# A change to a kernel

A Trainium2 kernel in raw Bass. Each change is traced through the code before it is run; then its result is given, and at the end why.

## The inputs

From the reference program:

~~~python
D_MODEL = 1024
BATCH = 1
SEQ = 512
DEPTH = 1
CHUNK = 64
Q_BLOCK = 128
POOL_WIDTH = D_MODEL // 2
POOL_WINDOWS = (2, 4, 8, 16)
N_POOL_GROUPS = len(POOL_WINDOWS)
POOL_GROUP = POOL_WIDTH // N_POOL_GROUPS
SB_HEAD_DIM = 64
SB_HEADS = (D_MODEL // 2) // SB_HEAD_DIM
SB_WIDTH = SB_HEADS * SB_HEAD_DIM
IN_WIDTH = POOL_WIDTH + 3 * SB_WIDTH
N_BRANCHES = 2
D_FF = 4 * D_MODEL
RMS_EPS = 1e-6
DEPTH_2 = 2
N_META = 16
N_A_LAYERS = DEPTH_2 // 2
N_B_LAYERS = DEPTH_2 - N_A_LAYERS
NORM_EPS = 1e-6
GDN_QK_HEADS = 8
GDN_V_HEADS = 16
GDN_DK = 128
GDN_DV = 128
GDN_CONV = 4
GDN_CHUNK = 64
GDN_QK_W = GDN_QK_HEADS * GDN_DK
GDN_V_W = GDN_V_HEADS * GDN_DV
GDN_CONV_W = 2 * GDN_QK_W + GDN_V_W
GDN_IN_W = GDN_CONV_W + GDN_V_W + 2 * GDN_V_HEADS
MLA_HEADS = 16
MLA_NOPE = 128
MLA_ROPE = 64
MLA_V = 128
MLA_Q_RANK = 256
MLA_KV_RANK = 128
MLA_QK = MLA_NOPE + MLA_ROPE
MLA_V_W = MLA_HEADS * MLA_V
MLA_IN_W = MLA_Q_RANK + MLA_V_W
ROPE_THETA = 10000.0
def setup_inputs(seed=0):
    out = dict(first_inputs(seed))
    for name, value in second_inputs(seed + 1).items():
        if name != "x":
            out[name + "_2"] = value
    return out
def setup_inputs(seed=0):
    import zlib
    import numpy as np
    out = dict(_drawn_inputs(seed))
    spreads = {}
    factors = {'pool_scale': 3.732,
     'b_gate': 8.0,
     'g_post_mix': 3.021,
     'g_pre_mlp': 3.278,
     'g_post_mlp': 3.426,
     'pre_norm_2': 2.696,
     'post_norm_2': 3.822,
     'gdn_out_norm_2': 5.064,
     'kv_norm_2': 5.725,
     'kv_latent_norm_2': 5.904,
     'mla_q_latent_norm_2': 8.0}
    for name, (base, spread) in spreads.items():
        noise = np.random.default_rng([zlib.crc32(name.encode()), seed]).standard_normal(out[name].shape)
        drawn = base * np.exp(spread * noise) if base else spread * noise
        out[name] = __import__('jax').numpy.asarray(drawn.astype(out[name].dtype))
    for name, factor in factors.items():
        out[name] = (out[name] * factor).astype(out[name].dtype)
    return out
~~~

## The kernel

This version passes the check below. Parts that the changes do not touch are left out, as marked.

~~~python
import concourse.bass as bass
import numpy as np
from concourse import mybir
from contextlib import ExitStack
F32 = mybir.dt.float32
FR = mybir.dt.float32r
BF16 = mybir.dt.bfloat16
ALU = mybir.AluOpType
ACT = mybir.ActivationFunctionType
AX = mybir.AxisListType
P = 128
D = 1024
KT = D // P
SEQ, META = 512, 16
T = META + SEQ
HALF = T // 2
PW = KT * P
RING = 4
AHEAD = 2
# ... lines 20 to 25 stand in the diff
P_GATE = P_PAIR + 16
P_BR = P_GATE + 12
P_OUT = P_BR + 8
P_FF = P_OUT + 8
P_GDN = P_FF + 64
P_KV = P_GDN + 64
P_MLA = P_KV + 5
PANELS = P_MLA + 48
STREAM = PANELS + AHEAD
NAMES = ("g_pre_mix", "pool_scale", "b_gate", "g_post_mix", "g_pre_mlp", "g_post_mlp",
         "pre_norm_0", "post_norm_0", "pre_norm_1", "post_norm_1", "kv_norm",
         "kv_latent_norm", "q_latent_norm", "out_norm", "eps", "inverse")
# ... lines 38 to 50 left out
def tokens(c):
    return (0, META) if c == 0 else (META + P * (c - 1), P)
def two(ap):
    return ap.rearrange("p (a b) -> p a b", a=2)
def build(nc, A, out):
    ctx = ExitStack()
    with ctx:
# ... lines 58 to 67 left out
        small = sb("small", 768)
        with nc.sbuf_tensor("wp_s", [P, 1024], FR) as wpt:
            wp_s = wpt[:].rearrange("p (h n) -> p h n", h=2)
        qs_f = sb("qs_f", 1024)
# ... lines 72 to 74 left out
        HS = sb("h_split", 2 * KT * T, FR)[:].rearrange("p (h k t) -> p h k t", h=2, k=KT)
        sm = sb("sm", 6 * CHUNKS * 16)[:].rearrange("p (a c n) -> p a c n", a=6, c=CHUNKS)
        smg = sb("smg", 6 * CHUNKS * HG)[:].rearrange("p (a c n) -> p a c n", a=6, c=CHUNKS)
# ... lines 78 to 80 left out
        F = sb("work", 9408)
        with nc.sbuf_tensor("y_split", [P, 2 * KT * T], FR) as yt:
            Y = yt[:].rearrange("p (h k t) -> p h k t", h=2, k=KT)
        OV = sb("ov", 2 * KT * T)
        with nc.sbuf_tensor("aux", [P, 3200], FR) as AUX:
            pass
        AX2 = sb("aux_f", 3200)
# ... lines 88 to 90 left out
        PS = ctx.enter_context(nc.psum_tensor("ps", [P, 8, 512], F32))
        def acc2(b):
            return PS[:, b:b + 2, 0:HALF]
# ... lines 94 to 122 left out
        QKV = F[:, KT * T:2 * KT * T].rearrange("p (k t) -> p k t", k=KT)
        xp = (OV[:, 0:3 + T], OV[:, 532:532 + 3 + T])
        cv = (OV[:, 1064:1064 + T], OV[:, 1592:1592 + T])
        ee = (OV[:, 2120:2120 + T], OV[:, 2648:2648 + T])
        l2s = (OV[:, 3176:3176 + T], OV[:, 3704:3704 + T])
        l2r = (OV[:, 4232:4232 + T], OV[:, 4760:4760 + T])
        def quad(t, at):
            return t[:, at:at + 512].rearrange("p (h n) -> p h n", h=HG)
        M = [quad(OV, 512 * c) for c in range(CHUNKS)]
        TN = [quad(OV, 2560 + 512 * c) for c in range(CHUNKS)]
        AT = [quad(OV, 5120 + 512 * c) for c in range(CHUNKS)]
        U = [quad(AX2, 512 * c) for c in range(CHUNKS)]
        S = quad(OV, 7680)
        E = quad(F, 8448)
# ... lines 137 to 143 stand in the diff
        VT = OV[:, 4224:4224 + 5 * 512].rearrange("p (c n) -> p c n", c=CHUNKS)
        PR = (OV[:, 0:T], OV[:, T:2 * T])
        PT = tuple(OV[:, 1100 + 640 * i:1740 + 640 * i].rearrange("p (c n) -> p c n", c=CHUNKS)
                   for i in range(2))
        rt = (OV[:, 2400:2400 + T], OV[:, 2930:2930 + T])
        rk = (OV[:, 3600:3600 + T], OV[:, 5000:5000 + T])
        ckv = AUX[:, 0:2 * T].rearrange("p (h t) -> p h t", h=2)
        cq = AUX[:, 2 * T:2 * T + 4 * SEQ].rearrange("p (h k t) -> p h k t", h=2, k=2)
        ba_e = OV[:, 3200:3440].rearrange("p (a c n) -> p a c n", a=3, c=CHUNKS)
        al_e = OV[:, 3440:3456]
        zm = (OV[:, 7000:7512], OV[:, 7512:8024])
        sems = {}
        def sem(name):
            if name not in sems:
                sems[name] = ctx.enter_context(nc.semaphore(name))
            return sems[name]
        landed = [sem(f"landed{i}") for i in range(RING)]
        hi_ready = sem("hi_ready")
        lo_ready = sem("lo_ready")
        used = sem("panel_used")
        def mat(i, n=P):
            return mats[0:n, i, 0:n]
        def col(name, i=0, n=P):
            return cols[0:n, COL[name] + i:COL[name] + i + 1]
        def turn(p, i, length):
            return p if i is None else p + i * length
        def split_high(act, p, i=None, length=0):
            s = p % RING
            rounds = 16 * (p // RING + 1)
            act.wait_ge(landed[s], rounds if i is None else rounds + i * (16 * length // RING))
            if p >= RING:
                act.wait_ge(used, turn(p - RING + 1, i, length))
            act.activation(wsp[:, s, 0, :], raw[:, s, :], ACT.Copy).then_inc(hi_ready, 1)
        def split_low(pool, p, i=None, length=0):
            s = p % RING
            pool.wait_ge(hi_ready, turn(p + 1, i, length))
            pool.tensor_tensor(wsp[:, s, 1, :], raw[:, s, :], wsp[:, s, 0, :].bitcast(F32),
                               ALU.subtract).then_inc(lo_ready, 1)
        def mm3(pe, o, wh, wl, xh, xl, start, stop):
            pe.matmul(o, wh, xh, start=start, stop=False)
            pe.matmul(o, wh, xl, start=False, stop=False)
            return pe.matmul(o, wl, xh, start=False, stop=stop)
# ... lines 186 to 190 left out
        def panel(p, kt):
            s = p % RING
            c = slice(kt * P, (kt + 1) * P)
            return wsp[:, s, 0, c], wsp[:, s, 1, c]
        def tile_512(pe, p, b, x, i=None, length=0, x_ready=None, signal=True):
            pe.wait_ge(lo_ready, turn(p + 1, i, length))
# ... lines 197 to 201 left out
            last.then_inc(used, 1)
        def tile_T(pe, p, b, x, i=None, length=0, x_ready=None):
            pe.wait_ge(lo_ready, turn(p + 1, i, length))
            for kt in range(KT):
                if x_ready is not None:
                    pe.wait_ge(*split_ready(x_ready, kt + 1))
                last = mm3t(pe, b, *panel(p, kt), x, kt, kt == 0, kt == KT - 1)
            last.then_inc(used, 1)
# ... lines 210 to 218 left out
        def norm_squares(act, tag, src, N, ready=None):
            for kt in range(KT):
                if ready is not None:
                    act.wait_ge(*ready(kt))
                if kt >= 2:
                    act.wait_ge(sem("norm_sum"), nth(tag, max(1, kt - 2), KT - 1))
                act.activation(N["sq"][kt % 2], src(kt), ACT.Square).then_inc(sem("norm_sq"), 1)
        def norm_sum(dve, tag, N):
            for kt in range(1, KT):
                dve.wait_ge(sem("norm_sq"), nth(tag, kt + 1))
                if kt > 1:
                    dve.wait_ge(sem("norm_sum"), nth(tag, kt - 1, KT - 1))
                dve.tensor_tensor(N["sum"], N["sq"][0] if kt == 1 else N["sum"], N["sq"][kt % 2],
                                  ALU.add).then_inc(sem("norm_sum"), 1)
        def norm_mean(pe, tag, N, wide, b=4, m=MEAN_D):
            pe.wait_ge(sem("norm_sum"), nth(tag, KT - 1, KT - 1))
# ... lines 235 to 240 left out
        def norm_rsqrt(act, tag, N, wide, b=4):
# ... lines 242 to 244 left out
            act.activation(dst, src, ACT.Ln, bias=col("eps")).then_inc(sem("norm_ln"), 1)
            act.wait_ge(sem("norm_ln"), nth(tag, 1, 1))
            act.activation(N["rs"], N["rs"], ACT.Exp, scale=-0.5).then_inc(sem("norm_rs"), 1)
# ... lines 248 to 281 left out
        def nth_z(g, t):
            return gst(g, 12, 16 + 8 + t + 1)
        def nth_mz(g, t):
            return gst(g, 4, 16 + 48 + t + 1)
        def clamp(dve, count, buf):
            dve.wait_ge(sem("sig_exp"), count)
            dve.tensor_scalar(buf, buf, BIG, None, ALU.min).then_inc(sem("sig_min"), 1)
        def sigmoid(act, count, buf, out_ap):
            act.wait_ge(sem("sig_min"), count)
            act.activation(buf, buf, ACT.Ln, bias=1.0).then_inc(sem("sig_ln"), 1)
            act.wait_ge(sem("sig_ln"), count)
            act.activation(out_ap, buf, ACT.Exp, scale=-1.0).then_inc(sem("sigmoid"), 1)
# ... lines 294 to 300 left out
        def gst(i, n, k):
            return i * n + k
# ... lines 303 to 367 left out
        def _(act):
# ... lines 369 to 397 left out
            with act.Fori(0, 4) as i:
# ... lines 399 to 408 left out
                   .then_inc(sem("sig_exp"), 1)
                sigmoid(act, i + 1, ge[0], gates[:, bass.ds(i, 1), :].rearrange("p a t -> p (a t)"))
                for j in range(2):
# ... lines 412 to 428 left out
                    for k in range(4):
                        st = 3 - k
                        act.wait_ge(sem("att_tri"), gst(i, 8, 4 * j + k + 1))
                        act.activation(aprob[:, TRI_OFF[st]:TRI_OFF[st] + SEQ - P * st],
                                       PS[:, 4 + st, P * st:SEQ], ACT.Exp).then_inc(sem("att_p"), 1)
                act.wait_ge(sem("att_pv"), gst(i, 2, 2))
                act.activation(Y[:, 0, bass.ds(4 + i, 1), REAL].rearrange("p a t -> p (a t)"),
                               PS[:, 3, :], ACT.Copy).then_inc(sem("o_hi"), 1)
            with act.Fori(0, 3) as i:
                for j in range(4):
                    b = j % 2
                    split_high(act, P_GATE + AHEAD + j, i, 4)
                    act.wait_ge(used, turn(P_GATE + j + 1, i, 4))
                    act.activation(ge[b], PS[:, b, :], ACT.Exp, scale=-1.0, bias=negb[:, bass.ds(4 + 4 * i + j, 1)])\
                       .then_inc(sem("sig_exp"), 1)
                    sigmoid(act, gst(i, 4, 4 + j + 1), ge[b],
                            gates[:, bass.ds(4 + 4 * i + j, 1), :].rearrange("p a t -> p (a t)"))
            with act.Fori(0, 2) as i:
                for j in range(4):
                    split_high(act, P_BR + AHEAD + j, i, 4)
                    act.wait_ge(sem("br_sum"), gst(i, 4, j + 1))
                    act.activation(HS[:, 0, bass.ds(4 * i + j, 1), REAL].rearrange("p a t -> p (a t)"),
                                   br_a[j % 2], ACT.Copy).then_inc(sem("br_hi"), 1)
# ... lines 452 to 459 left out
            with act.Fori(0, 4) as r:
                for m in range(8):
# ... lines 462 to 464 left out
                    act.wait_ge(used, turn(P_FF + m + 1, r, 16))
# ... lines 466 to 469 left out
                    act.activation(Y[:, 0, m, REAL], relu[b], ACT.Square).then_inc(sem("ff_hi"), 1)
# ... lines 471 to 479 left out
            act.activation(ba_e[:, 0, :, :], PS[:, 6, 0:160].rearrange("p (c n) -> p c n", c=CHUNKS)[:, :, 0:16],
                           ACT.Exp, scale=-1.0).then_inc(sem("ba_act"), 1)
            act.activation(al_e, rows_ab[:, 0:16], ACT.Exp).then_inc(sem("ba_act"), 1)
# ... lines 483 to 485 left out
            act.activation(ba_e[:, 2, :, :], ba_e[:, 2, :, :], ACT.Exp, scale=-1.0).then_inc(sem("ba_act"), 1)
            act.wait_ge(sem("ba_act"), 4)
            act.activation(ba_e[:, 2, :, :], ba_e[:, 2, :, :], ACT.Ln, bias=1.0).then_inc(sem("ba_act"), 1)
            act.wait_ge(sem("ba_pe"), 2)
            gcp = PS[:, 6, 0:160].rearrange("p (c a n) -> p c a n", c=CHUNKS, a=2)
            act.activation(sm[:, 2, :, :], gcp[:, :, 0, :], ACT.Copy).then_inc(sem("ba_act"), 1)
            act.activation(sm[:, 5, :, :], gcp[:, :, 1, :], ACT.Exp).then_inc(sem("ba_act"), 1)
            act.wait_ge(sem("ba_act"), 7)
            act.activation(sm[:, 3, :, :], sm[:, 2, :, :], ACT.Exp).then_inc(sem("ba_act"), 1)
            act.wait_ge(sem("ba_dve"), 7)
            act.activation(sm[:, 4, :, :], sm[:, 4, :, :], ACT.Exp).then_inc(sem("ba_act"), 1)
            with act.Fori(0, NG) as g:
                def lnexp(t):
                    sigmoid(act, nth_conv(g, t), ee[t % 2], ee[t % 2])
                for t in range(8):
                    split_high(act, P_GDN + AHEAD + t, g, 16)
                    act.wait_ge(used, turn(P_GDN + t + 1, g, 16))
# ... lines 503 to 511 left out
                    act.activation(ee[t % 2], cv[t % 2], ACT.Exp, scale=-1.0).then_inc(sem("sig_exp"), 1)
                lnexp(7)
                for t in range(4):
# ... lines 515 to 518 left out
                    act.activation(l2s[t % 2], QKV[:, t, :], ACT.Square).then_inc(sem("l2_sq"), 1)
# ... lines 520 to 525 left out
                    act.activation(l2r[t % 2], l2r[t % 2], ACT.Exp, scale=-0.5).then_inc(sem("l2_rs"), 1)
                for c in range(CHUNKS):
# ... lines 528 to 533 left out
                    act.activation(e, e, ACT.Exp, scale=-1.0).then_inc(sem("g_e"), 1)
                for s, (l, c) in enumerate(STEPS):
                    n = tokens(c)[1]
                    act.wait_ge(sem("g_q"), gst(g, NS, s + 1))
                    if s >= 2:
                        act.wait_ge(sem("g_d2"), gst(g, NS, s - 1))
                    rows = n // 2 if l == LEVELS - 1 else n
                    start = n // 2 if l == LEVELS - 1 else 0
# ... lines 542 to 584 stand in the diff
            norm_squares(act, "n4", lambda k: X[:, k, :], N2, ready=lambda k: added("nC", k + 1))
            norm_rsqrt(act, "n4", N2, True)
            norm_high(act, "n4", N2, hs(ALL))
            split_high(act, P_KV + AHEAD)
            act.wait_ge(used, P_KV + 1)
            act.activation(two(N2["sq"][0]), acc2(0), ACT.Square).then_inc(sem("lat_act"), 1)
            act.wait_ge(sem("lat_pe"), 1)
            act.activation(two(rt[0]), acc2(6), ACT.Ln, bias=col("eps")).then_inc(sem("lat_act"), 1)
            act.wait_ge(sem("lat_act"), 2)
            act.activation(rt[0], rt[0], ACT.Exp, scale=-0.5).then_inc(sem("lat_act"), 1)
            act.wait_ge(sem("lat_dve"), 1)
            act.activation(ckv[:, 0, :], rt[1], ACT.Copy).then_inc(sem("lat_act"), 1)
            split_high(act, P_KV + AHEAD + 1)
            split_high(act, P_KV + AHEAD + 2)
            act.wait_ge(used, P_KV + 3)
            norm_high(act, "n5", N2, hs(ALL))
            for t in range(2):
                split_high(act, P_KV + AHEAD + 3 + t)
                act.wait_ge(used, P_KV + 3 + t + 1)
                act.activation(N2r["sq"][t], PS[:, t, :], ACT.Square).then_inc(sem("lat_act"), 1)
            act.wait_ge(sem("lat_pe"), 2)
            act.activation(N2r["rs"], PS[:, 4, :], ACT.Ln, bias=col("eps")).then_inc(sem("lat_act"), 1)
            act.wait_ge(sem("lat_act"), 7)
            act.activation(N2r["rs"], N2r["rs"], ACT.Exp, scale=-0.5).then_inc(sem("lat_act"), 1)
            for t in range(2):
                act.wait_ge(sem("lat_dve"), 6 + 2 * t)
                act.activation(cq[:, 0, t, :], N2r["tmp"][t], ACT.Copy).then_inc(sem("lat_act"), 1)
            SCALE = float(192 ** -0.5)
            with act.Fori(0, NG) as g:
                split_high(act, P_MLA + AHEAD, g, 12)
                act.wait_ge(sem("m_kn"), g + 1)
                for h in range(HG):
                    act.activation(two(KN[:, h, :]), acc2(2 * h), ACT.Copy).then_inc(sem("kn_ev"), 1)
                split_high(act, P_MLA + AHEAD + 1, g, 12)
                act.wait_ge(used, turn(P_MLA + 2, g, 12))
# ... lines 620 to 650 left out
                for t in range(4):
                    split_high(act, P_MLA + AHEAD + 3 + t, g, 12)
                    c = gst(g, 4, t + 1)
                    act.wait_ge(used, turn(P_MLA + 3 + t + 1, g, 12))
                    if t >= 2:
                        act.wait_ge(sem("z_lo"), gst(g, 4, 16 + t - 1))
                    act.activation(zm[t % 2], PS[:, t % 2, :], ACT.Exp, scale=-1.0).then_inc(sem("sig_exp"), 1)
                    sigmoid(act, nth_mz(g, t), zm[t % 2], zm[t % 2])
                    act.wait_ge(sem("z_y"), 16 + c)
                    act.activation(Y[:, 0, t, REAL], zm[t % 2], ACT.Copy).then_inc(sem("z_hi"), 1)
# ... lines 661 to 665 left out
        def _(dve):
            def heads(ap, n, w):
                return ap.unsqueeze(2).to_broadcast([n, HG, w])
            def mat_h(i, n):
                return mats[0:n, i, 0:n].unsqueeze(1).to_broadcast([n, HG, n])
            def pairs(ap, n, w):
                return ap.unsqueeze(2).to_broadcast([n, 2, 2, w])
            def by_pair(ap):
                return ap.rearrange("p (a b) n -> p a b n", a=2)
            def bank(b, n, w, parts=HG):
                return PS[0:n, b, 0:parts * P].rearrange("p (h n) -> p h n", h=parts)[:, :, 0:w]
# ... lines 677 to 685 left out
            dve.tensor_tensor(wba_s[:, 1, :, :], wba_raw.rearrange("p (k n) -> p k n", k=KT),
                              wba_s[:, 0, :, :].bitcast(F32), ALU.subtract).then_inc(sem("wp_lo"), 1)
# ... lines 688 to 724 left out
            with dve.Fori(0, 4) as i:
# ... lines 726 to 742 left out
                dve.tensor_tensor(Y[:, 1, bass.ds(4 + i, 1), REAL].rearrange("p a t -> p (a t)"), PS[:, 3, :],
                                  Y[:, 0, bass.ds(4 + i, 1), REAL].rearrange("p a t -> p (a t)").bitcast(F32),
                                  ALU.subtract).then_inc(sem("o_lo"), 1)
# ... lines 746 to 748 left out
            dve.wait_ge(sem("sigmoid"), 16)
            with dve.Fori(0, 2) as i:
                for j in range(4):
# ... lines 752 to 754 left out
                    dve.wait_ge(used, turn(P_BR + j + 1, i, 4))
                    dve.tensor_tensor(br_a[b], PS[:, 2 * b, :], gate(0), ALU.mult).then_inc(sem("br_t"), 1)
# ... lines 757 to 760 left out
                    dve.tensor_tensor(br_a[b], br_a[b], br_b[b], ALU.add).then_inc(sem("br_sum"), 1)
# ... lines 762 to 766 left out
            with dve.Fori(0, 2) as i:
                for j in range(4):
                    dve.wait_ge(used, turn(P_OUT + j + 1, i, 4))
# ... lines 770 to 777 left out
            with dve.Fori(0, 4) as r:
                for m in range(8):
                    b, c = m % 2, gst(r, 8, m + 1)
                    dve.wait_ge(sem("ff_relu"), c)
                    dve.tensor_tensor(relu2[b], relu[b], relu[b], ALU.mult).then_inc(sem("ff_sq"), 1)
# ... lines 783 to 786 left out
                for m in range(8):
                    dve.wait_ge(used, turn(P_FF + 8 + m + 1, r, 16))
# ... lines 789 to 799 left out
            dve.tensor_tensor(ba_e[:, 1, :, :], ba[:, :, 16:32], dt_row, ALU.add).then_inc(sem("ba_dve"), 1)
            dve.tensor_scalar(ba_e[:, 0, :, :], ba_e[:, 0, :, :], 1.0, None, ALU.add).then_inc(sem("ba_dve"), 1)
# ... lines 802 to 805 left out
            dve.scalar_tensor_tensor(out=ba_e[:, 1, :, :], in0=ba_e[:, 1, :, :], scalar=0.0,
                                     in1=ba_e[:, 2, :, :], op0=ALU.max, op1=ALU.add).then_inc(sem("ba_dve"), 1)
            dve.wait_ge(sem("ba_dve"), 4)
            dve.wait_ge(sem("ba_act"), 2)
            dve.tensor_tensor(ba_e[:, 1, :, :], ba_e[:, 1, :, :],
                              al_e.unsqueeze(1).to_broadcast([P, CHUNKS, 16]), ALU.mult).then_inc(sem("ba_dve"), 1)
            dve.wait_ge(sem("ba_dve"), 5)
            dve.tensor_scalar(sm[:, 1, :, :], ba_e[:, 1, :, :], -1.0, None, ALU.mult).then_inc(sem("ba_dve"), 1)
# ... lines 814 to 818 left out
            dve.tensor_tensor(sm[:, 3, :, :], sm[:, 3, :, :], sm[:, 0, :, :], ALU.mult).then_inc(sem("ba_dve"), 1)
# ... lines 820 to 823 left out
            with dve.Fori(0, NG) as g:
# ... lines 825 to 832 left out
                def gated(t):
                    dve.wait_ge(sem("sigmoid"), nth_conv(g, t))
                    dve.tensor_tensor(QKV[:, t, :], cv[t % 2], ee[t % 2], ALU.mult).then_inc(sem("g_act"), 1)
                for t in range(8):
# ... lines 837 to 842 left out
                    for k in range(1, 4):
                        dve.wait_ge(sem("g_taps"), gst(g, 24, 3 * t + k))
                        dve.scalar_tensor_tensor(out=y, in0=x[:, k:k + T], scalar=cwg[:, 4 * t + k:4 * t + k + 1],
                                                 in1=y, op0=ALU.mult, op1=ALU.add)\
                           .then_inc(sem("g_taps") if k < 3 else sem("g_conv"), 1)
                    if t:
                        gated(t - 1)
                    clamp(dve, nth_conv(g, t), ee[t % 2])
                gated(7)
                for t in range(4):
                    dve.wait_ge(sem("l2_rs"), gst(g, 4, t + 1))
                    dve.wait_ge(sem("g_act"), gst(g, 8, 8))
# ... lines 855 to 861 stand in the diff
                    e = E[0:n, :, 0:n]
                    dve.wait_ge(sem("g_gr"), at)
                    if c:
                        dve.wait_ge(sem("g_at2"), at - 1)
                    dve.tensor_tensor(e, bank(4, n, n), heads(smg[0:n, 2, c, :], n, n), ALU.subtract)\
                       .then_inc(sem("g_d"), 1)
                    dve.wait_ge(sem("g_kk"), at)
                    dve.wait_ge(sem("g_e"), at)
                    kk = bank(5, n, n)
                    m, a = M[c][0:n, :, 0:n], AT[c][0:n, :, 0:n]
                    dve.tensor_tensor(by_pair(m), pairs(kk[:, 0:2, :], n, n), by_pair(e), ALU.mult)\
                       .then_inc(sem("g_m1"), 1)
                    dve.tensor_tensor(by_pair(a), pairs(kk[:, 2:4, :], n, n), by_pair(e), ALU.mult)\
# ... lines 875 to 878 left out
                    dve.tensor_tensor(a, a, mat_h(TRI_U, n), ALU.mult).then_inc(sem("g_at2"), 1)
# ... lines 880 to 889 left out
                for s in range(NS + 1):
                    if s < NS:
# ... lines 892 to 900 left out
                        u = joined(U[c][0:rows, :, 0:n], l, 1)
                        dve.tensor_tensor(u, u, joined(bank(2 + s % 2, rows, n), l, 1), ALU.subtract)\
                           .then_inc(sem("g_u"), 1)
                    if s - 1 in TURNED:
                        k = TURNED.index(s - 1)
                        l, c = STEPS[s - 1]
                        n = tokens(c)[1]
                        dve.wait_ge(sem("g_tr"), gst(g, NT, k + 1))
                        if k == 0:
# ... lines 910 to 961 stand in the diff
                    dve.wait_ge(sem("g_add"), gst(g, 8, m + 1))
                    dve.tensor_tensor(two(accT[:, m, :]), two(accT[:, m, :]), acc2(2 * (m % 2)), ALU.add)\
                       .then_inc(sem("g_add"), 1)
            norm_sum(dve, "nC", N2)
            norm_add(dve, "nC", lambda k: accT[:, k, :], "post_norm_0", N2, ALL)
            norm_sum(dve, "n4", N2)
            norm_apply(dve, "n4", lambda k: X[:, k, :], "kv_norm", N2, hs(ALL))
            dve.wait_ge(sem("lat_act"), 3)
            dve.scalar_tensor_tensor(out=two(rt[1]), in0=acc2(0), scalar=col("kv_latent_norm"), in1=two(rt[0]),
                                     op0=ALU.mult, op1=ALU.mult).then_inc(sem("lat_dve"), 1)
            dve.wait_ge(sem("lat_act"), 4)
            dve.tensor_tensor(ckv[:, 1, :], rt[1], ckv[:, 0, :].bitcast(F32), ALU.subtract)\
               .then_inc(sem("lat_dve"), 1)
            dve.wait_ge(used, P_KV + 3)
            dve.tensor_tensor(two(rk[0]), acc2(2), two(rope[:, 0, :]), ALU.mult).then_inc(sem("lat_dve"), 1)
            dve.tensor_tensor(two(rk[1]), acc2(4), two(rope[:, 1, :]), ALU.mult).then_inc(sem("lat_dve"), 1)
            dve.wait_ge(sem("lat_dve"), 4)
            dve.tensor_tensor(krope, rk[0], rk[1], ALU.add).then_inc(sem("lat_dve"), 1)
            norm_apply(dve, "n5", lambda k: X[:, k, :], "pre_norm_1", N2, hs(ALL), need="n4")
            for t in range(2):
                dve.wait_ge(sem("lat_act"), 8)
                dve.scalar_tensor_tensor(out=N2r["tmp"][t], in0=PS[:, t, :], scalar=col("q_latent_norm", t),
                                         in1=N2r["rs"], op0=ALU.mult, op1=ALU.mult).then_inc(sem("lat_dve"), 1)
# ... lines 985 to 989 left out
            with dve.Fori(0, NG) as g:
                dve.wait_ge(used, turn(P_MLA + 1, g, 12))
# ... lines 992 to 994 left out
                dve.wait_ge(used, turn(P_MLA + 3, g, 12))
# ... lines 996 to 1032 left out
                for t in range(4):
                    b, c = t % 2, gst(g, 4, t + 1)
                    clamp(dve, nth_mz(g, t), zm[b])
                    dve.wait_ge(sem("sigmoid"), nth_mz(g, t))
                    dve.tensor_tensor(zm[b], PS[:, b, :], zm[b], ALU.mult).then_inc(sem("z_silu"), 1)
                    dve.wait_ge(sem("z_silu"), 16 + c)
                    if t == 0:
                        dve.wait_ge(sem("m_oev"), gst(g, 16, 16))
                    dve.tensor_tensor(zm[b], QN[:, t, :], zm[b], ALU.mult).then_inc(sem("z_y"), 1)
                    dve.wait_ge(sem("z_hi"), 16 + c)
                    dve.tensor_tensor(Y[:, 1, t, REAL], zm[b], Y[:, 0, t, REAL].bitcast(F32), ALU.subtract)\
                       .then_inc(sem("z_lo"), 1)
                for m in range(8):
                    if m % 2 == 0:
                        dve.wait_ge(used, turn(P_MLA + 7 + m // 2 + 1, g, 12))
# ... lines 1048 to 1053 left out
        def _(pe):
            def quads(b, h, n, w):
                return PS[0:n, b, h * P:h * P + w]
# ... lines 1057 to 1118 left out
                    pe.wait_ge(sem("sig_exp"), gst(i, 4, 4 + j - 1))
                    tile_512(pe, P_GATE + j, j % 2, HS, i, 4)
            pe.wait_ge(sem("sig_exp"), 16)
# ... lines 1122 to 1167 left out
            with pe.Fori(0, NG) as g:
# ... lines 1169 to 1184 left out
                def decay_rows(b, c):
                    n = tokens(c)[1]
                    for h in range(HG):
                        last = pe.matmul(quads(b, h, P, n), smg[0:n, 1, c, h:h + 1].to_broadcast([n, P]),
                                         mat(TRI_U, n), start=True, stop=True)
                    return last
                for c in range(CHUNKS):
# ... lines 1192 to 1195 left out
                    decay_rows(4, c).then_inc(sem("g_gr"), 1)
# ... lines 1197 to 1245 left out
                for s, (l, c) in enumerate(STEPS):
# ... lines 1247 to 1256 left out
                    for h in range(HG):
                        last = pe.matmul(PS[first, s % 2, h * P + second.start:h * P + n],
                                         CL[s % 2][second, h, first], U[c][second, h, second],
                                         start=True, stop=True)
                    last.then_inc(sem("g_q"), 1)
                    if s:
                        join(s - 1)
                    if s - 2 in TURNED:
                        turn_u(s - 2)
                join(NS - 1)
                pe.wait_ge(sem("g_u"), gst(g, NS, NS))
                def norm_o(c):
# ... lines 1269 to 1330 stand in the diff
                        m = 2 * t + half
# ... lines 1332 to 1337 stand in the diff
            norm_mean(pe, "nC", N2, True)
            norm_mean(pe, "n4", N2, True)
            tile_T(pe, P_KV, 0, HS, x_ready="n4")
            pe.wait_ge(sem("lat_act"), 1)
            for a in range(2):
                last = pe.matmul(PS[:, 6 + a, 0:HALF], mat(MEAN_128), N2["sq"][0][:, a * HALF:(a + 1) * HALF],
                                 start=True, stop=True)
            last.then_inc(sem("lat_pe"), 1)
            pe.wait_ge(sem("norm_rs"), nth("n4", 1, 1))
            for t in range(2):
                tile_T(pe, P_KV + 1 + t, 2 + 2 * t, HS)
# ... lines 1349 to 1357 left out
            with pe.Fori(0, NG) as g:
                pe.wait_ge(sem("m_add"), gst(g, 8, 8))
                pe.wait_ge(lo_ready, turn(P_MLA + 1, g, 12))
# ... lines 1361 to 1372 left out
                last.then_inc(used, 1)
                for q in range(2):
                    pe.wait_ge(lo_ready, turn(P_MLA + 1 + q + 1, g, 12))
# ... lines 1376 to 1385 left out
                    last.then_inc(used, 1)
# ... lines 1387 to 1429 left out
                for t in range(4):
                    if t >= 2:
                        pe.wait_ge(sem("z_silu"), gst(g, 4, 16 + t - 1))
                    tile_512(pe, P_MLA + 3 + t, t % 2, HS, g, 12)
                pe.wait_ge(sem("z_lo"), gst(g, 4, 16 + 4))
                for t in range(4):
                    pe.wait_ge(lo_ready, turn(P_MLA + 7 + t + 1, g, 12))
# ... lines 1437 to 1443 left out
                    last.then_inc(used, 1)
                pe.wait_ge(lo_ready, turn(P_MLA + 12, g, 12))
                pe.wait_ge(sem("m_add"), gst(g, 8, 8 + 8))
                pe.matmul(PS[:, 7, 0:2], panel(P_MLA + 11, 0)[0], cq[:, 0, 0, 0:2],
                          start=True, stop=True).then_inc(used, 1)
# ... lines 1449 to 1543 left out
~~~

## The check

Each version is built for the chip and then run in the instruction-level simulator with its race detector on. The run must end, and the outputs must be finite and agree with the reference within bounds. A version can fail by a data race, a semaphore race, a deadlock, NaN or inf, wrong values, a read of memory that it has not written, or a refusal by the build. The simulator fills memory that was never written with NaN and refuses most reads of bytes that still belong to an earlier tile. The race detector takes semaphore waits and drains, with what follows from them, as order. Queue order serves between TensorE's matmuls and transposes, except in the row-tile case below; on another engine it does not order a compute instruction's write after an earlier compute instruction's read, whatever the distance. It also counts as data races, when nothing orders them, two engines on one PSUM bank and 32-partition quadrant, reads included; two matmuls from different row tiles of one tiling mode into one bank and quadrant; and two Pool instructions in which different Q7 cores both read or both write the same 16 partitions, the cores being counted from each operand's start partition. A wait on an engine's compute instruction covers its earlier compute instructions. Most reads of SBUF or PSUM bytes last written under another tensor's name are refused, padding included.

## Change 1, to the kernel above

~~~diff
--- before.py
+++ after.py
@@ -20,6 +20,7 @@
 NG = 4
 HG = 4
 CHUNKS = 5
+LATER = CHUNKS - 1
 BIG = 1.0e18
 P_U = 0
 P_PAIR = P_U + 4
@@ -137,7 +138,9 @@
         CL = (E, quad(AX2, 2560))
         QS = (quad(qs_f, 0), quad(qs_f, 512))
         VB, KD, R, VN, QD, SQO, RO = (quad(OV, 512 * i) for i in range(7))
-        zz = (OV[:, 8448 - 2 * T:8448 - T], OV[:, 8448 - T:8448])
+        SD = quad(OV, 4112)
+        zrow = (OV[:, 3584:3584 + T], qs_f[:, 0:T], F[:, 8448:8448 + T], AX2[:, 2560:2560 + T])
+        zsig = small[:, 0:T]
         KN = F[:, 4224:4224 + 4 * T].rearrange("p (h t) -> p h t", h=HG)
         QN = F[:, 6336:6336 + 4 * SEQ].rearrange("p (h t) -> p h t", h=HG)
         QR = F[:, 8384:8384 + 2 * SEQ].rearrange("p (h t) -> p h t", h=2)
@@ -542,43 +545,58 @@
                     act.activation(QS[s % 2][0:rows, :, start:n],
                                    PS[0:rows, s % 2, :].rearrange("p (h n) -> p h n", h=HG)[:, :, start:n],
                                    ACT.Copy).then_inc(sem("g_qs"), 1)
-                for c in range(CHUNKS):
-                    o, n = tokens(c)
+                def bank(b, w):
+                    return PS[:, b, :].rearrange("p (h n) -> p h n", h=HG)[:, :, 0:w]
+                def norm_o(c):
+                    n = tokens(c)[1]
                     at = gst(g, CHUNKS, c + 1)
-                    def bank(b, w=n):
-                        return PS[:, b, :].rearrange("p (h n) -> p h n", h=HG)[:, :, 0:w]
-                    act.wait_ge(sem("g_gr2"), at)
-                    if c:
-                        act.wait_ge(sem("g_o"), at - 1)
-                    act.activation(QD[:, :, 0:n], bank(2), ACT.Exp).then_inc(sem("g_eg"), 1)
-                    act.wait_ge(sem("g_vn"), at)
-                    if c:
-                        act.wait_ge(sem("g_su"), at - 1)
-                    act.activation(VN[0:n, :, :], PS[0:n, 4, :].rearrange("p (h n) -> p h n", h=HG),
-                                   ACT.Copy).then_inc(sem("g_vns"), 1)
-                    act.wait_ge(sem("g_o"), at)
-                    act.activation(SQO[:, :, 0:n], bank(5), ACT.Square).then_inc(sem("g_sqo"), 1)
                     act.wait_ge(sem("g_on"), at)
                     if c:
                         act.wait_ge(sem("g_store"), at - 1)
-                    act.activation(RO[:, :, 0:n], bank(7), ACT.Ln, bias=col("eps")).then_inc(sem("g_oln"), 1)
+                    act.activation(RO[:, :, 0:n], bank(2, n), ACT.Ln, bias=col("eps")).then_inc(sem("g_oln"), 1)
                     act.wait_ge(sem("g_oln"), at)
                     act.activation(RO[:, :, 0:n], RO[:, :, 0:n], ACT.Exp, scale=-0.5)\
                        .then_inc(sem("g_ro"), 1)
-                for t in range(4):
-                    split_high(act, P_GDN + AHEAD + 8 + t, g, 16)
-                    c = gst(g, 4, t + 1)
+                def exp_z(t):
                     act.wait_ge(used, turn(P_GDN + 8 + t + 1, g, 16))
-                    if t == 0:
-                        act.wait_ge(sem("g_store"), gst(g, CHUNKS, CHUNKS))
-                    if t >= 2:
-                        act.wait_ge(sem("z_lo"), gst(g, 4, t - 1))
-                    act.activation(two(zz[t % 2]), acc2(2 * (t % 2)), ACT.Exp, scale=-1.0)\
-                       .then_inc(sem("sig_exp"), 1)
-                    sigmoid(act, nth_z(g, t), zz[t % 2], zz[t % 2])
-                    act.wait_ge(sem("z_y"), c)
-                    act.activation(Y[:, 0, t, :], zz[t % 2], ACT.Copy).then_inc(sem("z_hi"), 1)
-                for t in range(4):
+                    if t:
+                        act.wait_ge(sem("z_silu"), gst(g, 4, t))
+                    act.activation(two(zsig), acc2(6), ACT.Exp, scale=-1.0).then_inc(sem("sig_exp"), 1)
+                def sigmoid_z(t):
+                    sigmoid(act, nth_z(g, t), zsig, zsig)
+                def high_y(t):
+                    act.wait_ge(sem("z_y"), gst(g, 4, t + 1))
+                    act.activation(Y[:, 0, t, :], zrow[t], ACT.Copy).then_inc(sem("z_hi"), 1)
+                for c in range(CHUNKS):
+                    n = tokens(c)[1]
+                    at = gst(g, CHUNKS, c + 1)
+                    if c < 4:
+                        split_high(act, P_GDN + AHEAD + 8 + c, g, 16)
+                    if c:
+                        act.wait_ge(sem("g_gr2"), gst(g, LATER, c))
+                        if c > 1:
+                            act.wait_ge(sem("g_o"), at - 1)
+                        act.activation(QD[:, :, 0:n], bank(2, n), ACT.Exp).then_inc(sem("g_eg"), 1)
+                        norm_o(c - 1)
+                    act.wait_ge(sem("g_vn"), at)
+                    if c:
+                        act.wait_ge(sem("g_o"), at - 1)
+                    act.activation(VN[0:n, :, :], PS[0:n, 3, :].rearrange("p (h n) -> p h n", h=HG),
+                                   ACT.Copy).then_inc(sem("g_vns"), 1)
+                    if 1 <= c < 4:
+                        exp_z(c - 1)
+                    act.wait_ge(sem("g_o"), at)
+                    act.activation(SQO[:, :, 0:n], bank(4, n), ACT.Square).then_inc(sem("g_sqo"), 1)
+                    if 1 <= c < 4:
+                        sigmoid_z(c - 1)
+                split_high(act, P_GDN + AHEAD + 12, g, 16)
+                norm_o(CHUNKS - 1)
+                exp_z(3)
+                high_y(0)
+                sigmoid_z(3)
+                for t in range(1, 4):
+                    high_y(t)
+                for t in range(1, 4):
                     split_high(act, P_GDN + AHEAD + 12 + t, g, 16)
             norm_squares(act, "nC", lambda k: accT[:, k, :], N2, ready=lambda k: (sem("g_add"), 8 * (NG + 1)))
             norm_rsqrt(act, "nC", N2, True)
@@ -855,7 +873,6 @@
                     dve.scalar_tensor_tensor(out=QKV[:, t, :], in0=QKV[:, t, :],
                                              scalar=float(128 ** -0.5) if t < 2 else 1.0, in1=l2r[t % 2],
                                              op0=ALU.mult, op1=ALU.mult).then_inc(sem("l2_done"), 1)
-                dve.memset(S, 0.0).then_inc(sem("g_s"), 1)
                 for c in range(CHUNKS):
                     n = tokens(c)[1]
                     at = gst(g, CHUNKS, c + 1)
@@ -910,52 +927,87 @@
                             dve.wait_ge(sem("g_t0"), gst(g, CHUNKS, CHUNKS))
                         dve.tensor_copy(joined(TN[c][0:n, :, 0:n], l, 0), joined(bank(4 + k % 2, n, n), l, 0))\
                            .then_inc(sem("g_tn"), 1)
+                def store(c):
+                    o, n = tokens(c)
+                    dve.wait_ge(sem("g_ro"), gst(g, CHUNKS, c + 1))
+                    dve.tensor_tensor(QKV[:, 4:8, o:o + n], bank(4, P, n), RO[:, :, 0:n], ALU.mult)\
+                       .then_inc(sem("g_store"), 1)
+                def copy_z(t):
+                    dve.wait_ge(used, turn(P_GDN + 8 + t + 1, g, 16))
+                    dve.tensor_copy(two(zrow[t]), acc2(6)).then_inc(sem("z_copy"), 1)
+                def silu_z(t):
+                    dve.wait_ge(sem("z_copy"), gst(g, 4, t + 1))
+                    dve.wait_ge(sem("sigmoid"), nth_z(g, t))
+                    dve.tensor_tensor(zrow[t], zrow[t], zsig, ALU.mult).then_inc(sem("z_silu"), 1)
+                def gate_y(t):
+                    dve.wait_ge(sem("z_silu"), gst(g, 4, t + 1))
+                    dve.wait_ge(sem("g_store"), gst(g, CHUNKS, CHUNKS))
+                    dve.scalar_tensor_tensor(out=zrow[t], in0=QKV[:, 4 + t, :], scalar=col("out_norm"),
+                                             in1=zrow[t], op0=ALU.mult, op1=ALU.mult).then_inc(sem("z_y"), 1)
+                def low_y(t):
+                    dve.wait_ge(sem("z_hi"), gst(g, 4, t + 1))
+                    dve.tensor_tensor(Y[:, 1, t, :], zrow[t], Y[:, 0, t, :].bitcast(F32), ALU.subtract)\
+                       .then_inc(sem("z_lo"), 1)
                 for c in range(CHUNKS):
                     o, n = tokens(c)
-                    at = gst(g, CHUNKS, c + 1)
-                    if c:
-                        dve.wait_ge(sem("g_r"), at - 1)
+                    at, later = gst(g, CHUNKS, c + 1), gst(g, LATER, c)
+                    if c == 1:
+                        dve.wait_ge(sem("g_vn"), at - 1)
+                    if c > 1:
+                        dve.wait_ge(sem("g_r"), later - 1)
                     dve.wait_ge(sem("g_kt"), at)
                     dve.tensor_tensor(VB[0:n, :, :], bank(1, n, P), heads(smg[0:n, 0, c, :], n, P), ALU.mult)\
                        .then_inc(sem("g_vb"), 1)
                     if c:
-                        dve.wait_ge(sem("g_su"), at - 1)
-                    for q in range(2):
-                        dve.tensor_tensor(KD[0:n, 2 * q:2 * q + 2, :],
-                                          PS[0:n, 0, q * P:(q + 1) * P].unsqueeze(1).to_broadcast([n, 2, P]),
-                                          smg[0:n, 4, c, 2 * q:2 * q + 2].unsqueeze(2).to_broadcast([n, 2, P]),
-                                          ALU.mult).then_inc(sem("g_kd"), 1)
-                    dve.wait_ge(sem("g_eg"), at)
-                    dve.tensor_tensor(by_pair(QD[:, :, 0:n]), by_pair(QD[:, :, 0:n]),
-                                      pairs(QKV[:, 0:2, o:o + n], P, n), ALU.mult).then_inc(sem("g_qd"), 1)
-                    dve.wait_ge(sem("g_ks"), at)
-                    dve.tensor_tensor(R[0:n, :, :], bank(3, n, P), heads(smg[0:n, 3, c, :], n, P), ALU.mult)\
-                       .then_inc(sem("g_r1"), 1)
-                    dve.wait_ge(sem("g_r1"), at)
-                    dve.wait_ge(sem("g_vb"), at)
-                    dve.tensor_tensor(R[0:n, :, :], VB[0:n, :, :], R[0:n, :, :], ALU.subtract)\
-                       .then_inc(sem("g_r"), 1)
-                    dve.wait_ge(sem("g_su"), at)
-                    dve.wait_ge(sem("g_s"), gst(g, CHUNKS + 1, c + 1))
-                    dve.tensor_tensor(S, S, heads(smg[:, 5, c, :], P, P), ALU.mult).then_inc(sem("g_s1"), 1)
-                    dve.wait_ge(sem("g_s1"), at)
-                    dve.tensor_tensor(S, S, bank(6, P, P), ALU.add).then_inc(sem("g_s"), 1)
-                    dve.wait_ge(sem("g_ro"), at)
-                    dve.tensor_tensor(QKV[:, 4:8, o:o + n], bank(5, P, n), RO[:, :, 0:n], ALU.mult)\
-                       .then_inc(sem("g_store"), 1)
-                for t in range(4):
-                    b, c = t % 2, gst(g, 4, t + 1)
-                    clamp(dve, nth_z(g, t), zz[b])
-                    dve.wait_ge(sem("sigmoid"), nth_z(g, t))
-                    dve.tensor_tensor(two(zz[b]), acc2(2 * b), two(zz[b]), ALU.mult).then_inc(sem("z_silu"), 1)
-                    dve.wait_ge(sem("z_silu"), c)
-                    if t == 0:
-                        dve.wait_ge(sem("g_store"), gst(g, CHUNKS, CHUNKS))
-                    dve.scalar_tensor_tensor(out=zz[b], in0=QKV[:, 4 + t, :], scalar=col("out_norm"), in1=zz[b],
-                                             op0=ALU.mult, op1=ALU.mult).then_inc(sem("z_y"), 1)
-                    dve.wait_ge(sem("z_hi"), c)
-                    dve.tensor_tensor(Y[:, 1, t, :], zz[b], Y[:, 0, t, :].bitcast(F32), ALU.subtract)\
-                       .then_inc(sem("z_lo"), 1)
+                        dve.wait_ge(sem("g_ks"), later)
+                        dve.tensor_tensor(R[0:n, :, :], bank(3, n, P), heads(smg[0:n, 3, c, :], n, P), ALU.mult)\
+                           .then_inc(sem("g_r1"), 1)
+                        dve.wait_ge(sem("g_r1"), later)
+                        dve.wait_ge(sem("g_vb"), at)
+                        dve.tensor_tensor(R[0:n, :, :], VB[0:n, :, :], R[0:n, :, :], ALU.subtract)\
+                           .then_inc(sem("g_r"), 1)
+                    if c < LATER:
+                        if c:
+                            dve.wait_ge(sem("g_su"), later)
+                        for q in range(2):
+                            dve.tensor_tensor(KD[0:n, 2 * q:2 * q + 2, :],
+                                              PS[0:n, 0, q * P:(q + 1) * P].unsqueeze(1).to_broadcast([n, 2, P]),
+                                              smg[0:n, 4, c, 2 * q:2 * q + 2].unsqueeze(2).to_broadcast([n, 2, P]),
+                                              ALU.mult).then_inc(sem("g_kd"), 1)
+                    if c:
+                        if c < LATER:
+                            dve.wait_ge(sem("g_s"), later)
+                            dve.tensor_tensor(SD, S, heads(smg[:, 5, c, :], P, P), ALU.mult)\
+                               .then_inc(sem("g_s1"), 1)
+                        dve.wait_ge(sem("g_eg"), later)
+                        dve.tensor_tensor(by_pair(QD[:, :, 0:n]), by_pair(QD[:, :, 0:n]),
+                                          pairs(QKV[:, 0:2, o:o + n], P, n), ALU.mult).then_inc(sem("g_qd"), 1)
+                        store(c - 1)
+                    if c >= 2:
+                        silu_z(c - 2)
+                    if 1 <= c < 4:
+                        copy_z(c - 1)
+                    if c < LATER:
+                        dve.wait_ge(sem("g_su"), gst(g, LATER, c + 1))
+                        if c:
+                            dve.wait_ge(sem("g_s1"), gst(g, LATER - 1, c))
+                            dve.tensor_tensor(S, SD, bank(5, P, P), ALU.add).then_inc(sem("g_s"), 1)
+                        else:
+                            dve.tensor_copy(S, bank(5, P, P)).then_inc(sem("g_s"), 1)
+                    if 1 <= c < 4:
+                        clamp(dve, nth_z(g, c - 1), zsig)
+                store(CHUNKS - 1)
+                gate_y(0)
+                copy_z(3)
+                clamp(dve, nth_z(g, 3), zsig)
+                gate_y(1)
+                low_y(0)
+                gate_y(2)
+                low_y(1)
+                silu_z(3)
+                gate_y(3)
+                low_y(2)
+                low_y(3)
                 for m in range(8):
                     if m % 2 == 0:
                         dve.wait_ge(used, turn(P_GDN + 12 + m // 2 + 1, g, 16))
@@ -1269,62 +1321,81 @@
                     n = tokens(c)[1]
                     at = gst(g, CHUNKS, c + 1)
                     pe.wait_ge(sem("g_sqo"), at)
-                    if c:
-                        pe.wait_ge(sem("g_oln"), at - 1)
+                    if c < CHUNKS - 1:
+                        pe.wait_ge(sem("g_eg"), gst(g, LATER, c + 1))
                     for h in range(HG):
-                        last = pe.matmul(quads(7, h, P, n), mat(MEAN_128), SQO[:, h, 0:n], start=True, stop=True)
+                        last = pe.matmul(quads(2, h, P, n), mat(MEAN_128), SQO[:, h, 0:n], start=True, stop=True)
                     last.then_inc(sem("g_on"), 1)
+                def z_part(t, a, k0, k1):
+                    if a == 0:
+                        pe.wait_ge(lo_ready, turn(P_GDN + 8 + t + 1, g, 16))
+                        if t:
+                            pe.wait_ge(sem("sig_exp"), nth_z(g, t - 1))
+                            pe.wait_ge(sem("z_copy"), gst(g, 4, t))
+                    for kt in range(k0, k1):
+                        c = slice(a * HALF, (a + 1) * HALF)
+                        last = mm3(pe, PS[:, 6 + a, 0:HALF], *panel(P_GDN + 8 + t, kt),
+                                   HS[:, 0, kt, c], HS[:, 1, kt, c], kt == 0, kt == KT - 1)
+                    if a == 1 and k1 == KT:
+                        last.then_inc(used, 1)
+                before = {0: (0, 0), 1: (0, 1), 2: (1, 0), 3: (2, 0), 4: (3, 0)}
+                after = {2: (1, 1), 3: (2, 1)}
                 for c in range(CHUNKS):
                     o, n = tokens(c)
-                    at = gst(g, CHUNKS, c + 1)
+                    at, later = gst(g, CHUNKS, c + 1), gst(g, LATER, c)
                     if c:
-                        pe.wait_ge(sem("g_kd"), gst(g, 2 * CHUNKS, 2 * c))
+                        pe.wait_ge(sem("g_kd"), gst(g, 2 * LATER, 2 * c))
                         pe.wait_ge(sem("g_vb"), at - 1)
-                    for q in range(2):
-                        pe.transpose(quads(0, q, n, P), QKV[:, 2 + q, o:o + n], mat(IDENT))
+                    if c < LATER:
+                        for q in range(2):
+                            pe.transpose(quads(0, q, n, P), QKV[:, 2 + q, o:o + n], mat(IDENT))
                     for h in range(HG):
                         last = pe.transpose(quads(1, h, n, P), QKV[:, 4 + h, o:o + n], mat(IDENT))
                     last.then_inc(sem("g_kt"), 1)
                     if c:
-                        pe.wait_ge(sem("g_eg"), at - 1)
-                    decay_rows(2, c).then_inc(sem("g_gr2"), 1)
-                    pe.wait_ge(sem("g_s"), gst(g, CHUNKS + 1, c + 1))
+                        if c > 1:
+                            pe.wait_ge(sem("g_oln"), at - 2)
+                        decay_rows(2, c).then_inc(sem("g_gr2"), 1)
+                        pe.wait_ge(sem("g_s"), later)
+                        pe.wait_ge(sem("g_vns"), at - 1)
+                        for q in range(2):
+                            last = pe.matmul(PS[0:n, 3, q * 256:(q + 1) * 256], QKV[:, 2 + q, o:o + n],
+                                             S[:, 2 * q:2 * q + 2, :], start=True, stop=True)
+                        last.then_inc(sem("g_ks"), 1)
+                        norm_o(c - 1)
+                    z_part(*before[c], 0, KT)
                     if c:
-                        pe.wait_ge(sem("g_r1"), at - 1)
-                    for q in range(2):
-                        last = pe.matmul(PS[0:n, 3, q * 256:(q + 1) * 256], QKV[:, 2 + q, o:o + n],
-                                         S[:, 2 * q:2 * q + 2, :], start=True, stop=True)
-                    last.then_inc(sem("g_ks"), 1)
-                    if c:
-                        norm_o(c - 1)
-                    pe.wait_ge(sem("g_r"), at)
-                    if c:
-                        pe.wait_ge(sem("g_vns"), at - 1)
+                        pe.wait_ge(sem("g_r"), later)
+                    else:
+                        pe.wait_ge(sem("g_vb"), at)
                     carry_wait(pe, n)
                     for h in range(HG):
-                        last = pe.matmul(quads(4, h, n, P), U[c][0:n, h, 0:n], R[0:n, h, :], start=True, stop=True)
+                        last = pe.matmul(quads(3, h, n, P), U[c][0:n, h, 0:n], (R if c else VB)[0:n, h, :],
+                                         start=True, stop=True)
                     last.then_inc(sem("g_vn"), 1)
+                    if c in after:
+                        z_part(*after[c], 0, KT)
+                    if c:
+                        pe.wait_ge(sem("g_qd"), later)
+                        pe.wait_ge(sem("g_store"), at - 1)
+                        for h in range(HG):
+                            pe.matmul(quads(4, h, P, n), S[:, h, :], QD[:, h, 0:n], start=True, stop=False,
+                                      skip_group_check=True)
                     pe.wait_ge(sem("g_vns"), at)
-                    pe.wait_ge(sem("g_qd"), at)
-                    if c:
-                        pe.wait_ge(sem("g_store"), at - 1)
+                    if c < LATER:
+                        pe.wait_ge(sem("g_kd"), gst(g, 2 * LATER, 2 * c + 2))
+                        if c:
+                            pe.wait_ge(sem("g_s"), later)
+                        for h in range(HG):
+                            last = pe.matmul(quads(5, h, P, P), KD[0:n, h, :], VN[0:n, h, :], start=True, stop=True)
+                        last.then_inc(sem("g_su"), 1)
                     for h in range(HG):
-                        pe.matmul(quads(5, h, P, n), S[:, h, :], QD[:, h, 0:n], start=True, stop=False)
-                        last = pe.matmul(quads(5, h, P, n), VN[0:n, h, :], AT[c][0:n, h, 0:n],
-                                         start=False, stop=True)
+                        last = pe.matmul(quads(4, h, P, n), VN[0:n, h, :], AT[c][0:n, h, 0:n],
+                                         start=c == 0, stop=True, skip_group_check=True)
                     last.then_inc(sem("g_o"), 1)
-                    pe.wait_ge(sem("g_kd"), gst(g, 2 * CHUNKS, 2 * c + 2))
-                    for h in range(HG):
-                        last = pe.matmul(quads(6, h, P, P), KD[0:n, h, :], VN[0:n, h, :], start=True, stop=True)
-                    last.then_inc(sem("g_su"), 1)
+                z_part(3, 1, 0, 4)
                 norm_o(CHUNKS - 1)
-                for t in range(4):
-                    if t < 2:
-                        pe.wait_ge(sem("g_store"), gst(g, CHUNKS, CHUNKS))
-                    else:
-                        pe.wait_ge(sem("z_silu"), gst(g, 4, t - 1))
-                    tile_T(pe, P_GDN + 8 + t, 2 * (t % 2), HS, g, 16)
-                pe.wait_ge(sem("z_lo"), gst(g, 4, 4))
+                z_part(3, 1, 4, KT)
                 for t in range(4):
                     pe.wait_ge(lo_ready, turn(P_GDN + 12 + t + 1, g, 16))
                     for half in range(2):
@@ -1332,6 +1403,8 @@
                         if m >= 2:
                             pe.wait_ge(sem("g_add"), gst(g, 8, 8 + m - 1))
                         for kt in range(4):
+                            if m == 0:
+                                pe.wait_ge(sem("z_lo"), gst(g, 4, kt + 1))
                             last = mm3t(pe, 2 * half, *panel(P_GDN + 12 + t, 4 * half + kt), Y, kt,
                                         kt == 0, kt == 3)
                     last.then_inc(used, 1)
~~~

### Trace

1. The hunks, in the diff's order.
- Constants: `LATER = 4` is added.
- Views: `zz` goes. `SD` is OV 4112–4624. `zrow` lies in OV 3584–4112, qs_f 0–528, F 8448–8976 and AX2 2560–3088. `zsig` is small 0–528.
- ACT: chunk loop with z work interleaved; means read bank 2, vn bank 3, o bank 4, z banks 6 and 7. Semaphores g_eg, g_on, g_oln, g_ro, g_vns, g_sqo, sig_exp, z_hi.
- DVE first hunk: the memset of S and its `g_s` increment go.
- DVE second hunk: `store`, `copy_z`, `silu_z`, `gate_y`, `low_y`; g_r, g_s, g_su now count 4 per group and g_s1 counts 3; new semaphore z_copy.
- PE: `norm_o` in bank 2, `z_part` in banks 6 and 7, S·QD split from VN·AT in bank 4, su in bank 5.
- PE output: per-kt z_lo waits replace one wait.

2. Space of the new views. OV holds 2·8·528 = 8448, F 9408, AX2 3200, qs_f 1024, small 768; the largest ends are 4624, 8976, 3088, 528 and 528. The seven quads VB to RO end at 3584, where `zrow[0]` starts, and `SD` starts at 4112, where it ends. `S` at 7680–8192 is clear of both. What else lies in `small` is in left-out lines.

3. Is old scratch still being read when `zrow` is written? `copy_z(0)` waits for `used` on panel P_GDN+8. That increment follows `pe.wait_ge(sem("g_u"), gst(g, NS, NS))` and the PE reads of TN, QS and CL, so those reads are finished.

4. S without the memset. At c=0 PE multiplies U by VB, not R, and `dve.tensor_copy(S, bank(5, P, P))` writes S after g_su reaches 4g+1. At c=1 PE waits `g_s` at `later` = 4g+1 before reading S. For c=1, SD is written after that same count, and S = SD + bank 5 waits g_su = 4g+2 and g_s1 = 3g+1. PE issues S·QD before su, so the su increment covers that read of S. At c=3 the counts are g_su 4g+4 and g_s1 3g+3; c=4 uses neither.

5. KD and VB. KD has two increments for each of four chunks; at c=4 PE waits 8g+8, which is reached. VB at c=1 waits `g_vn` at 5g+1, which releases PE's direct read of VB. At c=3 it waits g_r = 4g+2, chunks 1 and 2.

6. Bank 2 alternates decay and mean. At c=1 decay needs no g_oln, since g_u has released the bank; PE's `norm_o(0)` waits g_eg = 4g+1, so ACT has read the decay. At c=2 decay waits g_oln = 5g+1, chunk 0. `norm_o(4)` waits g_sqo(4), which ACT issues after Ln of chunk 3 and covers it.

7. Can the interleaving stall? At c=1 PE waits g_s(0), g_vns(0), g_sqo(0) and g_eg(1), all produced without PE's later work. It then does z tile 0, waits g_r(1), does vn, and waits g_qd(1) and g_store(0); DVE reaches both after KD. `copy_z(0)` waits only for z tile 0, already issued. ACT's sigmoid waits for DVE's clamp after g_su(1), which PE gives without waiting for the sigmoid. Panel 12's split at c=2 needs `used` through panel 8, given at c=1; panel 14's needs panel 10, finished at c=3. At the end, `exp_z(3)` needs silu 2, done at c=4. The loop progresses.

8. Who reads banks 6 and 7? ACT's `exp_z` has `act.wait_ge(used, turn(P_GDN + 8 + t + 1, g, 16))`, then `act.activation(two(zsig), acc2(6), ACT.Exp, ...)`. DVE's `copy_z` has the same `used` wait, then `dve.tensor_copy(two(zrow[t]), acc2(6))`. Both read all 128 partitions of both banks. Is there an order between them?

9. Test at t=0. ACT runs `exp_z(0)` after VN copy 1, with only the `used` wait because t is 0. VN copy 1 waits g_vn(1), which needs g_r(1); DVE issued that before `copy_z(0)`, so it says nothing about the copy. The other way, DVE's waits before the copy are g_eg(1) and g_ro(0), both from ACT work before the VN copy. `clamp`, which waits sig_exp, comes after the copy and after the S update. The copy's own signal, z_copy, is waited on only by `silu_z` and PE's next z tile; sig_exp, by the clamp and that PE tile. Neither reader waits for the other.

10. Later tiles. For t=1 ACT adds a wait on z_silu(0); DVE issues silu 0 just before `copy_z(1)`, so it still does not cover the copy. For t=3 ACT waits silu 2, while `copy_z(3)` follows `store(4)` and `gate_y(0)`; unordered again. In the removed code DVE's product from the z banks followed the wait on `sigmoid`, which placed it after ACT's Exp. The Trainium skill's PSUM page includes a ScalarE read against a VectorE read of one bank and quadrant among the measured collisions, and the stated check counts reads too. This is a bank race.

11. Bank 4's accumulation. For c≥1 PE issues four S·QD matmuls with `start=True`, one per h, all in bank 4, then su if `c < LATER`, then four VN·AT matmuls with `start=c == 0`, that is False. The Trainium skill's PSUM page says a starting matmul clears the written bits of the whole 2 KiB bank in the quadrants written. After h=3 starts, the bits of h=0, 1 and 2 are clear, so their VN·AT overwrites S·QD; only h=3 adds. The old loop finished each h before the next start. `skip_group_check=True` does not alter the bits. Three of four heads lose their inter-chunk term from chunk 1 on: a second fault, giving finite wrong values.

12. The output hunk: at m=0 the waits run over kt 0–3, reaching z_lo = 4g+4 before any later m. Y rows are therefore ready.

13. Weighing. The unordered ACT and DVE reads of banks 6 and 7 hold in the dependency order for every group, and the detector should meet them during the run. The lost S·QD sums would be seen only when outputs are compared. The forecast is a data race first, with wrong values behind it.

Verdict before the run: it fails with a data race (chance of passing: 3 in 100).

### Result

The version failed with a data race.

~~~text
PsumBankConflict: PSUM bank conflict (core 0): Activation READ(ps) and the earlier DVE READ(ps) both use PSUM bank 6, partitions 0-31, and nothing orders them: the earlier instruction is DVE instruction #558 and engine Activation is only synchronized with DVE instructions through #552.
Prior Instruction I-3617 : DVE TensorCopy wait:S[panel_used]>=R[DVE_tmp_3614] out=[dt.float32@ov_set+3584:[[8448, 128], [1, 528]]] in=[dt.float32@ps_set+3072:[[4096, 128], [512, 2], [1, 264]]]  update:S[z_copy]++1
Current Instruction I-1654 : ACT Activation wait:S[panel_used]>=R[Activation_tmp_1651] out=[dt.float32@small_set:[[768, 128], [1, 528]]] in=[dt.float32@ps_set+3072:[[4096, 128], [512, 2], [1, 264]], 0, -1, 0] func=ActivationFunctionType.Exp  update:S[sig_exp]++1
~~~

## Trying a fix

Steps 8 to 10 found it: Activation I-1654 is the Exp of `exp_z`, DVE I-3617 (#558) the `copy_z`, both reading bank 6, with Activation synchronized only through #552. Ordering Exp after `z_copy` supplies the edge. Step 11's cleared bits in bank 4 are mended too.

~~~diff
--- before.py
+++ after.py
@@ -562,4 +562,5 @@
                     if t:
                         act.wait_ge(sem("z_silu"), gst(g, 4, t))
+                    act.wait_ge(sem("z_copy"), gst(g, 4, t + 1))
                     act.activation(two(zsig), acc2(6), ACT.Exp, scale=-1.0).then_inc(sem("sig_exp"), 1)
                 def sigmoid_z(t):
@@ -1380,5 +1381,5 @@
                         pe.wait_ge(sem("g_store"), at - 1)
                         for h in range(HG):
-                            pe.matmul(quads(4, h, P, n), S[:, h, :], QD[:, h, 0:n], start=True, stop=False,
+                            pe.matmul(quads(4, h, P, n), S[:, h, :], QD[:, h, 0:n], start=h == 0, stop=False,
                                       skip_group_check=True)
                     pe.wait_ge(sem("g_vns"), at)
~~~

`z_copy` reaches 4g+t+1 without the Exp it now precedes: `copy_z(0)` needs g_ro(0) and g_eg(1), both earlier on ACT, and later copies need only earlier sigmoids and norms. So no cycle arises. In bank 4 one start clears the bits, the other heads overwrite their own columns, and all four VN·AT products add. S·QD still precedes su. The chief remaining risk is what `zsig` overwrites in `small`, whose layout is left out. Chance of passing: 80 in 100.

The patched version passed the check.

The run confirms that the two edits together pass; it tested neither alone, so the `start=h == 0` edit rests on step 11's rule, and the patched version was not run on a chip. The added wait cures the race, giving up the freedom of the two reads to overlap. `copy_z` waiting on `sig_exp` would also order them. "Later copies need only earlier sigmoids and norms" is false: each also waits for `used`. No cycle follows from that, since before it finishes z tile t PE waits for no `exp_z` later than that of tile t-1.

## Why change 1 failed

The deciding rule is that two engines may not touch one PSUM bank and quadrant unordered, reads included. It is in the check and in the Trainium skill's PSUM page. Before the change, DVE's product from the z banks followed the `sigmoid` wait and so came after ACT's Exp.

A chip would be harmed whenever the reads overlap: that page reports error 1004 and mostly wrong data for a ScalarE read against a VectorE read.

The trace in hindsight. The forecast of a data race was right, and steps 8 to 10 decided it; step 9's pair is the one reported.

Step 11's accumulation fault was not run to values, since the race came first. The patched version does not have it, but no run held that fault alone, so the wrong values stay a reading of the code.

Step 2 left the other contents of `small` to left-out lines. The patched version keeps `zsig` there, which settles that doubt for the check, though not for the chip.

To carry over. When a change lets two engines read one PSUM bank and quadrant, the same columns or not, check that the waits place one read after the other, directly or through another engine; a shared wait on the producer orders neither. When a bank's matmuls are regrouped across heads, recount which `start=True` clears bits that later accumulating matmuls need.
